# A change to a kernel

A Trainium2 kernel in raw Bass. Each change is traced through the code before it is run; then its result is given, and at the end why.

## The inputs

From the reference program:

~~~python
D_MODEL = 1024
BATCH = 1
SEQ = 256
DEPTH = 2
CTX_LEN = 256
GRID_W = 64
D_FF = 2816
N_MOD = 9
EPS = 1e-6
ROPE_BASE = 10000.0
Q_BLOCK = 128
MLA_HEADS = 8
MLA_NOPE = 64
MLA_ROPE = 32
MLA_V = 64
MLA_Q_LORA = 384
MLA_KV_LORA = 256
CONV_CH = 512
CONV_WIDTH = 31
HEAD_DIM = 64
GQA_HEADS = 8
GQA_KV_HEADS = 2
NA_HEADS = 8
WIN_H = 8
WIN_W = 16
EVEN_KV_COLS = MLA_KV_LORA + MLA_ROPE
EVEN_CONV_OFF = EVEN_KV_COLS + MLA_Q_LORA
EVEN_COLS = EVEN_CONV_OFF + 2 * CONV_CH
GQA_KV_W = GQA_KV_HEADS * HEAD_DIM
GQA_Q_W = GQA_HEADS * HEAD_DIM
NA_W = NA_HEADS * HEAD_DIM
ODD_KV_COLS = 2 * GQA_KV_W + 2 * NA_W
ODD_COLS = ODD_KV_COLS + GQA_Q_W + NA_W
MIX_OUT = MLA_HEADS * MLA_V + CONV_CH
N_HEADS_DIFF = 4
N_HEADS_FOX = 4
N_HEADS_SB = 4
N_HEADS_DSA = 4
N_IDX_HEADS = 8
IDX_DIM = 64
TOPK_MAX = 256
ROPE_THETA = 500000.0
ROPE_DIM = HEAD_DIM // 4
N_BRANCH = 4
NORM_EPS = 1e-6
SUBLN_EPS = 1e-5
W_DIFF = N_HEADS_DIFF * 2 * HEAD_DIM
W_FOX = N_HEADS_FOX * HEAD_DIM
def setup_inputs(seed=0):
    out = dict(first_inputs(seed))
    for name, value in second_inputs(seed + 1).items():
        if name != "x":
            out[name + "_2"] = value
    return out
def setup_inputs(seed=0):
    import zlib
    import numpy as np
    out = dict(_drawn_inputs(seed))
    spreads = {}
    factors = {'l0_ffn1_norm': 8.0,
     'l0_mix_norm': 8.0,
     'l0_mla_q_norm': 8.0,
     'l0_mla_kv_norm': 8.0,
     'l0_mla_q_gain': 8.0,
     'l0_mla_k_gain': 8.0,
     'l0_conv_glu_b': 8.0,
     'l0_conv_dw_b': 6.041,
     'l0_conv_ln_g': 8.0,
     'l0_conv_ln_b': 8.0,
     'l0_ffn2_norm': 8.0,
     'l1_ffn1_norm': 8.0,
     'l1_mix_norm': 8.0,
     'l1_gqa_q_gain': 8.0,
     'l1_gqa_k_gain': 8.0,
     'l1_na_q_gain': 8.0,
     'l1_na_k_gain': 8.0,
     'l1_na_rpb': 26.644,
     'l1_ffn2_norm': 8.0,
     'ffn1_norm_2': 4.103,
     'mix_norm_2': 3.796,
     'lam_q1_2': 24.467,
     'lam_q2_2': 2.931,
     'lam_k2_2': 5.419,
     'diff_gain_2': 64.0,
     'b_gate_2': 64.0,
     'ffn2_norm_2': 5.024,
     'final_norm_2': 8.673}
    for name, (base, spread) in spreads.items():
        noise = np.random.default_rng([zlib.crc32(name.encode()), seed]).standard_normal(out[name].shape)
        drawn = base * np.exp(spread * noise) if base else spread * noise
        out[name] = __import__('jax').numpy.asarray(drawn.astype(out[name].dtype))
    for name, factor in factors.items():
        out[name] = (out[name] * factor).astype(out[name].dtype)
    return out
~~~

## The kernel

This version passes the check below. Parts that the changes do not touch are left out, as marked.

~~~python
from contextlib import ExitStack
import numpy as np
import concourse.bass as bass
from concourse import mybir
F32 = mybir.dt.float32
F32R = mybir.dt.float32r
ACT = mybir.ActivationFunctionType
ALU = mybir.AluOpType
AX = mybir.AxisListType
P = 128
D = 1024
KD = D // P
LAT, CTX = 256, 256
TOK = LAT + CTX
# ... lines 15 to 18 left out
HD = 64
HEADS = 8
MLA_ROPE = 32
GRID_W = 64
WIN_W = 16
RPB_H, RPB_W = 15, 31
CONV_W = 31
PAD = CONV_W // 2
ROPE2 = 16
# ... lines 28 to 31 left out
RING = 4
# ... lines 33 to 35 left out
class Tally:
    def __init__(self, sem):
        self.sem, self.base = sem, 0
    def close(self, n):
        self.base += n
# ... lines 41 to 46 left out
def constant_table():
    parts, rows = {}, {}
    def put(name, a):
        full = np.zeros((P, a.shape[1]), np.float32)
        full[: a.shape[0]] = a
# ... lines 52 to 59 stand in the diff
        r = np.zeros((n, P), np.float32)
        for i in range(0, n, 2):
            r[i + 1, i] = -1.0
# ... lines 63 to 69 stand in the diff
        r[i, ROPE2 // 2 + i] = 1.0
    put("turn16", r)
    t = np.arange(LAT)
    for n in (64, 32):
        q = n // 4
# ... lines 75 to 82 stand in the diff
    put("causal", np.concatenate([np.where(key <= q + P * i, 0.0, MASKED) for i in range(2)], 1).astype(np.float32))
    put("strict", np.concatenate([(q + P * i < key) for i in range(2)], 1).astype(np.float32))
# ... lines 85 to 88 left out
    at, col = {}, 0
    for name, a in parts.items():
        at[name] = (rows[name], col, a.shape[1])
        col += a.shape[1]
    return np.ascontiguousarray(np.concatenate(list(parts.values()), axis=1)), at
def selector():
    return np.repeat(np.eye(4, dtype=np.float32), LAT, axis=1)
def vector_rows():
    rows, at = [], {}
    def put(name, source, n, width=P, layer=None, off=0):
        at[name] = sum(r[2] for r in rows)
        rows.append((source, layer, n, width, off))
    put("c", "c", 8)
    put("c_ctx", "c_ctx", 8)
    for l in (0, 1):
        put(f"mod_b{l}", f"l{l}_mod_b", 72)
        for m in ("ffn1", "mix", "ffn2"):
# ... lines 106 to 115 stand in the diff
    put("ln_b", "l0_conv_ln_b", 4)
    put("dw_w", "l0_conv_dw_w", CONV_W * 4)
# ... lines 118 to 137 left out
def weight_plan(w):
    plan = []
    def add(name, n, load, dmas=1, looped=True):
# ... lines 141 to 144 left out
    def ffn(name, layer, mat_in, mat_out):
        m, o = by_chunk(mat_in), by_chunk(mat_out)
        kh = KF // 2
        for half, tag in enumerate("ab"):
            at = half * kh
# ... lines 150 to 211 left out
def each_unit(engine, first, last, body, looped=True):
    full = (last - first) // RING if looped else 0
# ... lines 214 to 243 left out
    total = k.plan[-1].start + k.plan[-1].n
    @block.sync
    def _(sp):
        load_weights(k, sp, spec.start + RING, min(spec.start + spec.n + RING, total))
def halves(tokens):
    return [(0, slice(0, LAT)), (1, slice(LAT, TOK))][: tokens // LAT]
def one(t, h, rows=slice(None), col=slice(None)):
    if isinstance(h, int):
        return t[rows, h, col]
    return t[rows, bass.ds(h, 1), col].rearrange("p o n -> p (o n)")
def column(t, n, rows=slice(None)):
    return t[rows, cols(n, 1)]
def norm_tokens(k, tokens, gain, shift=None, dst=None):
    x, dst = k.x, k.h if dst is None else dst
    squared, mean, root, scaled = (k.tally(n) for n in ("squared", "mean_done", "root_done", "scaled"))
    T = slice(0, tokens)
# ... lines 260 to 274 left out
        def _(pe):
            for c in range(KD):
                pe.wait_ge(squared.sem, squared.base + c + 1)
                mm = k.nc.tensor.matmul(k.psum[:, 0, T], k.const("ones"), k.mix[:, c, T], start=c == 0, stop=c == KD - 1)
            mm.then_inc(mean.sem, 1)
# ... lines 280 to 293 left out
    T = slice(0, tokens)
# ... lines 295 to 297 left out
        def _(pe):
            def unit(i, c):
                slot = wait_weights(k, pe, spec, i, c)
                for t in range(tiles):
                    for kc in range(chunks):
                        mm = k.nc.tensor.matmul(k.psum[:, 2 * slot + t, T], tile_of(k.slots[slot], kc, t),
                                                source[:, kc, T], start=kc == 0, stop=kc == chunks - 1)
                mm.then_inc(k.unit_done, 1)
            each_unit(pe, 0, spec.n, unit)
# ... lines 307 to 321 left out
def norm_heads(k, src, rows, groups, n, mean, gain, scale=1.0, eps=None):
    squared, mean_done, root, inv, normed = (k.tally(t) for t in ("squared", "mean_done", "root_done", "inverse_done", "normed"))
# ... lines 324 to 338 left out
        def _(pe):
            with pe.Fori(0, groups // 2) as i:
                for u in range(2):
                    pe.wait_ge(squared.sem, i * 2 + (squared.base + u + 1))
                    k.nc.tensor.matmul(k.psum[:, u, N], mean, k.square[R, u, N], start=True, stop=True)\
                        .then_inc(mean_done.sem, 1)
        @block.vector
        def _(dve):
            with dve.Fori(0, groups // 2) as i:
                for u in range(2):
                    dve.wait_ge(root.sem, i * 2 + (root.base + u + 1))
                    k.nc.vector.reciprocal(k.rinvs[R, u, N], k.roots[R, u, N]).then_inc(inv.sem, 1)
                    dve.wait_ge(inv.sem, i * 2 + (inv.base + 2 + u + 1))
                    row = one(src, i * 2 + u, R, N)
                    k.nc.vector.scalar_tensor_tensor(row, row, gain, k.rinvs[R, u, N], ALU.mult, ALU.mult)\
                        .then_inc(normed.sem, 1)
# ... lines 355 to 362 left out
        bank, product = (t[R, u, 0:n * LAT].rearrange("p (g t) -> p g t", g=n) for t in (k.psum, k.square))
        return rows_, bank, product, *(t.unsqueeze(1).broadcast_to([rows, n, LAT]) for t in (cos, sin))
    def each_step(engine, body):
        full = groups // 2
# ... lines 367 to 376 left out
        def _(pe):
            pe.sem_inc(by_sin.sem, 2)
            def step(i, u, n):
                pe.wait_ge(by_sin.sem, i + (by_sin.base + 1))
                for g in range(n):
                    mm = k.nc.tensor.matmul(k.psum[:, u, g * LAT:(g + 1) * LAT], turn, one(src, i * 2 + g, R, N),
                                            start=True, stop=True)
                mm.then_inc(turned.sem, 1)
            each_step(pe, step)
        @block.gpsimd
        def _(pool):
            def step(i, u, n):
                x, _, _, c, _ = operands(i, u, n)
                pool.wait_ge(turned.sem, i + (turned.base + 1))
                k.nc.gpsimd.tensor_tensor(x, x, c, ALU.mult).then_inc(by_cos.sem, 1)
            each_step(pool, step)
        @block.vector
        def _(dve):
            def step(i, u, n):
                x, bank, product, _, s = operands(i, u, n)
                dve.wait_ge(turned.sem, i + (turned.base + 1))
                k.nc.vector.tensor_tensor(product, bank, s, ALU.mult).then_inc(by_sin.sem, 1)
                dve.wait_ge(by_sin.sem, i + (by_sin.base + 3))
                dve.wait_ge(by_cos.sem, i + (by_cos.base + 1))
                k.nc.vector.tensor_tensor(x, x, product, ALU.add).then_inc(rotated.sem, 1)
            each_step(dve, step)
    for t, n in ((turned, steps), (by_cos, steps), (by_sin, steps + 2), (rotated, steps)):
        t.close(n)
def attention(k, pairs, key_tiles, staging, score, value, width, dst, difference=None):
    nc, J = k.nc, 4
    keys = key_tiles * P
# ... lines 408 to 411 left out
    S = [k.psum[:, j, 0:keys] for j in range(J)]
# ... lines 413 to 420 left out
        def _(pool):
            with pool.Fori(0, pairs) as b:
                copies = staging(b)
                for n, (to, of) in enumerate(copies):
                    last = nc.gpsimd.tensor_copy(to, of)
                last.then_inc(t["staged"].sem, 1)
                pool.wait_ge(t["scored"].sem, b * J + (t["scored"].base + J))
# ... lines 428 to 526 left out
    def sb(name, shape):
        return stack.enter_context(k.nc.sbuf_tensor(f"{name}_{k.scope}", shape, F32R))
# ... lines 529 to 531 left out
    k.rows = [k.roots[:, 1, 0:tokens], k.rinvs[:, 1, 0:tokens]]
    return stack
def half_ffn(k, tokens, name, layer, gain, shift, gate):
    nc, T = k.nc, slice(0, tokens)
# ... lines 536 to 538 left out
    first, total = specs[0].start, sum(s.n for s in specs)
# ... lines 540 to 559 left out
    with ffn_buffers(k, tokens, depth), nc.Block() as block:
        total_units = k.plan[-1].start + k.plan[-1].n
        @block.sync
        def _(sp):
            load_weights(k, sp, first + RING, min(first + total + RING, total_units))
# ... lines 565 to 569 left out
                nc.scalar.activation(k.square[:, c % 2, T], k.x[:, c, T], ACT.Square).then_inc(t["squared"].sem, 1)
# ... lines 571 to 601 left out
                pe.wait_ge(t["squared"].sem, t["squared"].base + c + 1)
                nc.tensor.matmul(k.psum[:, 0, T], k.const("ones"), k.square[:, c % 2, T], start=c == 0, stop=c == KD - 1)\
# ... lines 604 to 638 left out
        def _(dve):
# ... lines 640 to 651 left out
            for c in range(KD):
# ... lines 653 to 655 left out
                for cond, part in parts_of_tokens:
                    row, high = k.rows[c % 2][:, part], k.normed[0][:, c, part].bitcast(F32)
                    if shift is None:
                        last = nc.vector.tensor_tensor(k.normed[1][:, c, part], row, high, ALU.subtract)
                    else:
                        last = nc.vector.scalar_tensor_tensor(k.normed[1][:, c, part], row, shift(c, cond), high,
# ... lines 662 to 665 left out
            for s, spec in enumerate(specs):
# ... lines 667 to 676 left out
                def unit_out(i, c, spec=spec):
# ... lines 678 to 680 left out
                    for cond, part in (halves(tokens) if callable(gate) else [(0, T)]):
                        row = one(k.x, chunk, col=part)
                        last = nc.vector.scalar_tensor_tensor(row, k.psum[:, 2 * slot, part],
# ... lines 684 to 695 left out
    tiles = (k.n_rows + P - 1) // P
    rows = k.arena[:, 4 * D:4 * D + tiles * P].rearrange("p (t n) -> p t n", t=tiles)
    loads = []
    for name, (source, layer, n, width, off) in zip(k.vec_at, k.vec_rows):
        src = w[source] if layer is None else w[source][layer:layer + 1]
# ... lines 701 to 716 left out
            nc.vector.memset(rows, 0.0).then_inc(t["cleared"].sem, 1)
            nc.vector.memset(k.eps[:, :], EPS).then_inc(t["cleared"].sem, 1)
            nc.vector.memset(k.eps5[:, :], 1e-5).then_inc(t["cleared"].sem, 1)
            nc.vector.memset(k.half_pi[:, :], float(np.pi / 2)).then_inc(t["cleared"].sem, 1)
# ... lines 721 to 726 left out
        def _(sp):
            sp.dma_start(tokens[:, 0:2, :], w["x"][0].rearrange("(t p) n -> p t n", p=P)).then_inc(t["tokens_landed"].sem, 16)
            sp.dma_start(tokens[:, 2:4, :], w["ctx"][0].rearrange("(t p) n -> p t n", p=P)).then_inc(t["tokens_landed"].sem, 16)
            sp.dma_start(k.consts[:, :], w["constants"]).then_inc(t["consts_landed"].sem, 16)
            load_weights(k, sp, 0, RING)
        @block.scalar
        def _(act):
            act.wait_ge(t["cleared"].sem, 1)
# ... lines 735 to 760 left out
def conditioning(k, l):
# ... lines 762 to 765 left out
    rows = [k.square[0:2, 0, n * 256:(n + 1) * 256] for n in range(2)] + [k.roots[0:2, 0, n * 256:(n + 1) * 256] for n in range(2)]
    with nc.Block() as block:
# ... lines 768 to 789 left out
        def _(dve):
# ... lines 791 to 807 left out
            for m, name in enumerate(("ffn1", "mix", "ffn2")):
                gain = k.vec_at[f"{name}_{l}"]
# ... lines 810 to 831 left out
def ending(k, out):
    nc = k.nc
    turned, placed, stored = (k.tally(n) for n in ("tokens_turned", "tokens_placed", "stored"))
    rows = k.arena[:, 0:2 * D].rearrange("p (t n) -> p t n", t=2)
    with nc.Block() as block:
        @block.tensor
        def _(pe):
            for tt in range(2):
                for c in range(KD):
                    mm = nc.tensor.transpose(k.psum[:, 2 * tt + c // 4, (c % 4) * P:(c % 4 + 1) * P],
                                             k.h[:, c, tt * P:(tt + 1) * P], k.const("ident"))
                    if c % 4 == 3:
                        mm.then_inc(turned.sem, 1)
        @block.vector
        def _(dve):
            for n in range(4):
                dve.wait_ge(turned.sem, turned.base + n + 1)
                nc.vector.tensor_copy(rows[:, n // 2, (n % 2) * BANK:(n % 2 + 1) * BANK], k.psum[:, n, :])\
                    .then_inc(placed.sem, 1)
        @block.sync
        def _(sp):
            for n in range(4):
                sp.wait_ge(placed.sem, placed.base + n + 1)
                sp.dma_start(out[0][(n // 2) * P:(n // 2 + 1) * P, (n % 2) * BANK:(n % 2 + 1) * BANK],
                             rows[:, n // 2, (n % 2) * BANK:(n % 2 + 1) * BANK]).then_inc(stored.sem, 16)
# ... lines 857 to 865 stand in the diff
    sums = [k.side[:, at:at + TOK] for at in (4 * 2 * (LAT + 2 * PAD), 4 * 2 * (LAT + 2 * PAD) + TOK)]
    sums += [k.mix[:, c, :] for c in (6, 7)]
    n_conv = 4
    with nc.Block() as block:
        stream_ahead(k, block, spec)
        @block.gpsimd
# ... lines 872 to 877 stand in the diff
                slot = wait_weights(k, pe, spec, 0, c)
# ... lines 879 to 898 left out
        def _(dve):
            dve.wait_ge(cleared.sem, cleared.base + 2)
            for c in range(spec.n):
                slot = wait_product(k, dve, spec, 0, c)
                dve.wait_ge(first.sem, first.base + c + 1)
                if c >= n_conv:
# ... lines 905 to 907 left out
                    continue
                nc.vector.scalar_tensor_tensor(
# ... lines 910 to 931 stand in the diff
            for chunks, rows, _ in groups:
                for c in chunks:
                    nc.scalar.activation(k.h[0:rows, c, :], k.mix[0:rows, c, :], ACT.Square).then_inc(squared.sem, 1)
            for g, (chunks, rows, _) in enumerate(groups):
                act.wait_ge(mean.sem, mean.base + g + 1)
                if g == 2:
                    act.wait_ge(inv.sem, inv.base + 1)
                nc.scalar.activation(k.roots[0:rows, g % 2, :], k.psum[0:rows, g, :], ACT.Sqrt, bias=k.eps[0:rows, 0:1],
                                     scale=1.0 / (rows * len(chunks)))\
                    .then_inc(root.sem, 1)
        @block.tensor
        def _(pe):
            done = 0
            for g, (chunks, rows, _) in enumerate(groups):
                for n, c in enumerate(chunks):
                    done += 1
                    pe.wait_ge(squared.sem, squared.base + done)
                    mm = nc.tensor.matmul(k.psum[0:rows, g, :], k.const("ones")[0:rows, 0:rows], k.h[0:rows, c, :],
                                          start=n == 0, stop=n == len(chunks) - 1)
                mm.then_inc(mean.sem, 1)
        @block.vector
        def _(dve):
            for g, (chunks, rows, gain) in enumerate(groups):
                dve.wait_ge(root.sem, root.base + g + 1)
# ... lines 956 to 965 stand in the diff
        stream_ahead(k, block, spec)
# ... lines 967 to 972 stand in the diff
            def free_bank():
# ... lines 974 to 977 left out
            for pair in range(HEADS // 2):
                bank = free_bank()
# ... lines 980 to 984 left out
            for tt in range(4):
                bank = free_bank()
# ... lines 987 to 992 left out
            for h in range(HEADS):
                bank = free_bank()
# ... lines 995 to 1000 left out
        def _(dve):
            for n in range(HEADS // 2 + 4 + HEADS):
                dve.wait_ge(item.sem, item.base + n + 1)
# ... lines 1004 to 1033 stand in the diff
    done = k.tally("derived")
    with k.nc.Block() as block:
        @block.vector
        def _(dve):
            for name in names:
                c = column(k.vec, k.vec_at[name])
                k.nc.vector.tensor_scalar(c, c, scale, None, ALU.mult).then_inc(done.sem, 1)
    done.close(len(names))
def convolution(k, acc):
    nc, C = k.nc, 4
    t = {n: k.tally(n) for n in ("mean_done", "centred", "squared", "root_done", "inverse_done", "normed")}
    dst = [k.mix[:, 4 + c, :] for c in range(C)]
    with nc.Block() as block:
# ... lines 1047 to 1058 left out
        def _(pe):
            for c in range(C):
                mm = nc.tensor.matmul(k.psum[:, 0, :], k.const("mean512"), acc[c], start=c == 0, stop=c == C - 1)
            mm.then_inc(t["mean_done"].sem, 1)
            for c in range(C):
                pe.wait_ge(t["squared"].sem, t["squared"].base + c + 1)
                mm = nc.tensor.matmul(k.psum[:, 1, :], k.const("mean512"), k.h[:, c, :], start=c == 0, stop=c == C - 1)
            mm.then_inc(t["mean_done"].sem, 1)
        @block.scalar
        def _(act):
            for c in range(C):
                act.wait_ge(t["centred"].sem, t["centred"].base + c + 1)
                nc.scalar.activation(k.h[:, c, :], acc[c], ACT.Square).then_inc(t["squared"].sem, 1)
            act.wait_ge(t["mean_done"].sem, t["mean_done"].base + 2)
            nc.scalar.activation(k.root[:, :], k.psum[:, 1, :], ACT.Sqrt, bias=k.eps[:, 0:1]).then_inc(t["root_done"].sem, 1)
# ... lines 1074 to 1076 left out
    for name, n in dict(mean_done=2, centred=C, squared=C, root_done=1, inverse_done=1, normed=C).items():
        t[name].close(n)
def odd_mixer(k, w):
# ... lines 1080 to 1086 stand in the diff
    spec = k.spec("in1")
    first, landed, masked = k.tally("first_bank_out"), k.tally("bias_landed"), k.tally("bias_masked")
# ... lines 1089 to 1094 stand in the diff
                slot = wait_weights(k, pe, spec, 0, c)
# ... lines 1096 to 1102 left out
                if c in (0, 3, 4):
                    n = P if c == 0 else 256
                    for tt in range(4):
                        at = k.psum[:, 2 * slot + 1, tt * P:(tt + 1) * P] if c == 0 else \
# ... lines 1107 to 1111 left out
        def place(engine, copy, bank, c):
            slot = (spec.start + c) % RING
            src = k.psum[:, 2 * slot + bank, :]
            if c == 0 and bank == 1:
                return copy(k.v_shared[:, :, :], src.rearrange("p (t e) -> p t e", t=4))
            if c in (3, 4):
                return copy(k.v[:, 2 * bank:2 * bank + 2, (c - 3) * 256:(c - 2) * 256], src.rearrange("p (t e) -> p t e", t=2))
# ... lines 1119 to 1125 stand in the diff
            for r in range(rows):
                for j in range(rows):
                    src = bass.AP(w["l1_na_rpb"].tensor, (j - r + RPB_H // 2) * RPB_W + RPB_W // 2 - GRID_W + 1,
                                  [[1, GRID_W], [RPB_H * RPB_W, HEADS], [1, GRID_W]])
                    dst = bias[(r % 2) * GRID_W:(r % 2 + 1) * GRID_W, r // 2, :, j * GRID_W:(j + 1) * GRID_W]
                    act.dma_start(dst, src).then_inc(landed.sem, 16)
            for c in range(spec.n):
                wait_product(k, act, spec, 0, c)
                place(act, lambda o, i: nc.scalar.activation(o, i, ACT.Copy), 0, c).then_inc(first.sem, 1)
# ... lines 1135 to 1146 left out
    scaled_gains(k, HD ** -0.5, ["gqa_q", "na_q"])
    for src, n, T, gain in ((ck, 2, TOK, "gqa_k"), (nk, HEADS, TOK, "na_k"), (cq, HEADS, LAT, "gqa_q"), (nq, HEADS, LAT, "na_q")):
# ... lines 1149 to 1166 stand in the diff
    step, done = k.tally("angle_step"), k.tally("table_done")
    R = slice(0, ROPE2)
    ang, turns, low = k.square[R, 0, 0:LAT], k.square[R, 1, 0:LAT], k.roots[R, 0, 0:LAT]
# ... lines 1170 to 1174 left out
    with nc.Block() as block:
        @block.vector
        def _(dve):
            n = [0]
            def chained(ins):
# ... lines 1180 to 1185 stand in the diff
            chained(nc.vector.tensor_scalar(turns, turns, -magic, None, ALU.add))
# ... lines 1187 to 1191 left out
        def _(act):
            act.wait_ge(step.sem, step.base + 8)
            nc.scalar.activation(low, ang, ACT.Abs).then_inc(done.sem, 1)
            nc.scalar.activation(k.sin2, ang, ACT.Sin).then_inc(done.sem, 1)
            act.wait_ge(done.sem, done.base + 1)
            nc.scalar.activation(k.cos2, low, ACT.Sin, scale=-1.0, bias=k.half_pi[R, 0:1]).then_inc(done.sem, 1)
# ... lines 1198 to 1200 left out
HEAD_AT = dict(aq=0, ak=8, dq=16, dk=20, iq=24, ik=32, bq=33, bk=37, cq=41, ck=45)
N_HEADS2 = 49
SCALED_UNITS = (0, 1, 4, 8, 10)
def project_heads(k, l):
    nc, spec = k.nc, k.spec(f"in_b{l}")
    first = k.tally("first_bank_out")
    T = slice(0, LAT)
    n_qk, n_v = len(QK_COLUMNS), len(V_COLUMNS)
# ... lines 1209 to 1214 stand in the diff
                slot = wait_weights(k, pe, spec, 0, c)
# ... lines 1216 to 1232 left out
        def head_of(c):
            return 4 * c if c < 8 else HEAD_AT["bq"] + 4 * (c - 8)
        @block.scalar
        def _(act):
            for c in range(spec.n):
                slot = wait_product(k, act, spec, 0, c)
# ... lines 1239 to 1250 stand in the diff
        @block.vector
        def _(dve):
            for c in range(spec.n):
                slot = wait_product(k, dve, spec, 0, c)
                dve.wait_ge(first.sem, first.base + c + 1)
# ... lines 1256 to 1262 stand in the diff
                else:
                    last = nc.vector.tensor_copy(k.index_weight, bank[:, 0:16])
# ... lines 1265 to 1292 left out
        def _(act):
            nc.scalar.activation(mag, k.forget, ACT.Abs).then_inc(t["magnitude"].sem, 1)
            act.wait_ge(t["magnitude"].sem, t["magnitude"].base + 1)
            nc.scalar.activation(mag, mag, ACT.Exp, scale=-1.0).then_inc(t["exp_done"].sem, 1)
            act.wait_ge(t["dots"].sem, t["dots"].base + 2)
            nc.scalar.activation(k.lam_exp[:, 0:2], k.lam_exp[:, 0:2], ACT.Exp).then_inc(t["lambda_exp"].sem, 1)
            act.wait_ge(t["exp_done"].sem, t["exp_done"].base + 1)
            nc.scalar.activation(mag, mag, ACT.Ln, bias=1.0).then_inc(t["log_done"].sem, 1)
        @block.sync
        def _(sp):
            sp.dma_start(k.sel, k.selector).then_inc(t["selector_landed"].sem, 16)
# ... lines 1304 to 1321 left out
        def _(act):
            for n in range(2 * n_pairs):
                act.wait_ge(t["scored"].sem, t["scored"].base + n + 1)
                if n >= 2:
                    act.wait_ge(t["summed"].sem, t["summed"].base + 2 * (n - 1))
                nc.scalar.activation(k.square[:, n % 2, :], k.psum[:, n, :], ACT.Relu).then_inc(t["rectified"].sem, 1)
# ... lines 1328 to 1370 left out
        _, _, weights = buf(h)
# ... lines 1372 to 1394 left out
                nc.tensor.matmul(bank[:, 0:LAT], k.const("ones"), kept[:, LAT:TOK], start=False, stop=True)
# ... lines 1396 to 1455 left out
def merge_branches(k, l):
    nc, spec = k.nc, k.spec(f"merge_b{l}")
    T = slice(0, LAT)
# ... lines 1459 to 1463 left out
    with nc.Block() as block:
# ... lines 1465 to 1481 left out
        def _(act):
            def unit(i, c):
                slot = wait_product(k, act, spec, i, c)
                act.wait_ge(k.banks_free, i * RING + (RING + spec.start + c - 1))
                for n, (gate, _, _) in enumerate(parts[c % 2]):
                    at = i * (RING // 2) + (bias + gate * KD + c // 2)
# ... lines 1488 to 1493 left out
        def _(dve):
            def unit(i, c):
# ... lines 1496 to 1501 left out
                if c % 2 == 0:
                    nc.vector.tensor_tensor(row, tmp[:, 0:LAT], tmp[:, LAT:TOK], ALU.add).then_inc(k.banks_free, 1)
                else:
                    nc.vector.tensor_tensor(row, row, tmp[:, 0:LAT], ALU.add).then_inc(summed.sem, 1)
                    dve.wait_ge(summed.sem, i * (RING // 2) + (summed.base + c // 2 + 1))
                    nc.vector.tensor_tensor(row, row, tmp[:, LAT:TOK], ALU.add).then_inc(k.banks_free, 1)
            each_unit(dve, 0, spec.n, unit)
    opened.close(spec.n), product.close(spec.n), summed.close(spec.n // 2)
def hybrid_mixer(k, l):
# ... lines 1511 to 1522 stand in the diff
    attention(k, 4, 2, queries("aq"), score, lambda b, hh, kt: k.va[:, kt, bass.ds(b * P, P)], P,
              lambda b: one(k.mix, b, col=slice(0, LAT)), difference=k.minus_lam)
    scaled_gains(k, 1.0 - lambda_init(l), [f"diff{l}"])
    norm_heads(k, k.mix, P, 4, LAT, k.const("ones"), column(k.vec, k.vec_at[f"diff{l}"]), scale=1.0 / P, eps=k.eps5)
    def score(ps, b, hh, qt):
# ... lines 1528 to 1530 left out
        return nc.tensor.matmul(ps, k.const("ones")[0:4, :], one(k.minus_cum, b * 2 + hh), start=False, stop=True)
# ... lines 1532 to 1535 left out
    def score(ps, b, hh, qt):
        logits(ps, "dq", hh, qt, b * 2 + (HEAD_AT["dk"] + hh))
        return nc.tensor.matmul(ps, k.const("ident"), k.chosen[:, qt, :], start=False, stop=True)
    attention(k, 2, 2, queries("dq"), score, lambda b, hh, kt: k.dv[:, kt, bass.ds(b * P + hh * HD, HD)], HD,
              lambda b: one(k.mix, b, col=slice(LAT, TOK)))
# ... lines 1541 to 1547 stand in the diff
    k.dv = k.v_shared[:, :, :].rearrange("p a b -> p (a b)").rearrange("p (t e) -> p t e", t=2)
    at = [0]
# ... lines 1550 to 1556 left out
    k.chosen, k.score = side(P, 2, LAT), side(P, 2, LAT)
    k.best, k.index_weight = side(P, 2, 8), side(P, 16)
    k.lam_exp, k.minus_lam = side(P, 2), side(P, 1)
def second_block(k, w):
    k.cos2, k.sin2 = k.r_stage[0:ROPE2, 0, :], k.r_stage[0:ROPE2, 1, :]
    k.selector = w["selector"].rearrange("j (h t) -> j h t", h=4)
    rope_tables(k)
    for l in (0, 1):
        for m in ("ffn1", "mix", "ffn2"):
            at_gain = k.vec_at[f"{m}_b{l}"]
            gain = lambda c, cond, at_gain=at_gain: column(k.vec, at_gain + c)
# ... lines 1568 to 1574 left out
def mixer_buffers(k):
    stack = ExitStack()
    k.scope += 1
    def sb(name, shape):
        return stack.enter_context(k.nc.sbuf_tensor(f"{name}_{k.scope}", shape, F32))
    k.h, k.mix = sb("h", [P, KD, TOK]), sb("mix", [P, KD, TOK])
    k.arena = sb("arena", [P, 12800])
# ... lines 1582 to 1587 left out
def program(nc, w, out):
    rows, vec_at = vector_rows()
    _, const_at = constant_table()
    with ExitStack() as ctx:
        def sb(name, shape, dt=F32):
            return ctx.enter_context(nc.sbuf_tensor(name, shape, dt))
# ... lines 1594 to 1600 left out
        k.vec_rows, k.vec_at, k.n_rows = rows, vec_at, sum(r[2] for r in rows)
# ... lines 1602 to 1607 stand in the diff
        k.mod = sb("mod", [P, N_MOD * KD, 2])
        k.gain, k.gate = sb("gain", [P, 3, KD, 2]), sb("gate", [P, 2, KD, 2])
        k.lam = sb("lam", [P, 2, 4, HD])
# ... lines 1611 to 1617 stand in the diff
        k.psum = ctx.enter_context(nc.psum_tensor("psum", [P, 8, BANK], F32))
# ... lines 1619 to 1655 left out
~~~

## The check

Each version is built for the chip and then run in the instruction-level simulator with its race detector on. The run must end, and the outputs must be finite and agree with the reference within bounds. A version can fail by a data race, a semaphore race, a deadlock, NaN or inf, wrong values, a read of memory that it has not written, or a refusal by the build. The simulator fills memory that was never written with NaN and refuses most reads of bytes that still belong to an earlier tile.

## Change 1, to the kernel above

~~~diff
--- before.py
+++ after.py
@@ -52,8 +52,11 @@
         parts[name] = full
         rows[name] = a.shape[0]
     put("ident", np.eye(P, dtype=np.float32))
-    for n in (512, 64, 32):
+    for n in (512, 64):
         put(f"mean{n}", np.full((min(n, P), P), 1.0 / n, np.float32))
+    mean = np.zeros((P, P), np.float32)
+    mean[:HD, :HD], mean[HD:HD + MLA_ROPE, HD:HD + MLA_ROPE] = 1.0 / HD, 1.0 / MLA_ROPE
+    put("mean96", mean)
     put("ones", np.ones((P, P), np.float32))
     put("later", np.tril(np.ones((P, P), np.float32), -1))
     def pairs(n):
@@ -63,7 +66,9 @@
             r[i, i + 1] = 1.0
         return r
     put("turn64", pairs(64))
-    put("turn32", pairs(32))
+    turn = np.zeros((P, P), np.float32)
+    turn[HD:HD + MLA_ROPE, HD:HD + MLA_ROPE] = pairs(MLA_ROPE)[:, 0:MLA_ROPE]
+    put("turn96", turn)
     r = np.zeros((ROPE2, P), np.float32)
     for i in range(ROPE2 // 2):
         r[ROPE2 // 2 + i, i] = -1.0
@@ -75,8 +80,11 @@
         inv = (np.float32(10000.0) ** (-np.arange(q, dtype=np.float32) / np.float32(q))).astype(np.float32)
         ang = np.concatenate([(t // GRID_W).astype(np.float32)[:, None] * inv,
                               (t % GRID_W).astype(np.float32)[:, None] * inv], axis=1)
-        put(f"cos{n}", np.repeat(np.cos(ang), 2, axis=1).T.astype(np.float32))
-        put(f"sin{n}", np.repeat(np.sin(ang), 2, axis=1).T.astype(np.float32))
+        at, name = (0, "64") if n == 64 else (HD, "96")
+        cos, sin = np.ones((P, LAT), np.float32), np.zeros((P, LAT), np.float32)
+        cos[at:at + n], sin[at:at + n] = np.repeat(np.cos(ang), 2, axis=1).T, np.repeat(np.sin(ang), 2, axis=1).T
+        put(f"cos{name}", cos)
+        put(f"sin{name}", sin)
     f = (np.float32(500000.0) ** (-np.arange(0, ROPE2, 2, dtype=np.float32) / np.float32(ROPE2))).astype(np.float32)
     put("freq", np.concatenate([f, f])[:, None])
     q, key = np.arange(P)[:, None], np.arange(LAT)[None, :]
@@ -106,10 +114,8 @@
             put(f"{m}_{l}", f"l{l}_{m}_norm", 8)
     put("q_norm", "l0_mla_q_norm", 3)
     put("kv_norm", "l0_mla_kv_norm", 2)
-    put("qg_nope", "l0_mla_q_gain", 1, 64)
-    put("qg_rope", "l0_mla_q_gain", 1, 32, off=64)
-    put("kg_nope", "l0_mla_k_gain", 1, 64)
-    put("kg_rope", "l0_mla_k_gain", 1, 32, off=64)
+    put("mla_q", "l0_mla_q_gain", 1, HD + MLA_ROPE)
+    put("mla_k", "l0_mla_k_gain", 1, HD + MLA_ROPE)
     put("glu_b", "l0_conv_glu_b", 8)
     put("dw_b", "l0_conv_dw_b", 4)
     put("ln_g", "l0_conv_ln_g", 4)
@@ -857,9 +863,8 @@
             sp.wait_ge(stored.sem, 64)
 def even_mixer(k):
     nc = k.nc
-    qn = k.arena[0:HD, 0:HEADS * TOK].rearrange("p (h t) -> p h t", h=HEADS)
-    kn = k.arena[0:HD, HEADS * TOK:2 * HEADS * TOK].rearrange("p (h t) -> p h t", h=HEADS)
-    qr = k.arena[0:MLA_ROPE, 2 * HEADS * TOK:2 * HEADS * TOK + 9 * TOK].rearrange("p (h t) -> p h t", h=9)
+    qn, kn = (k.arena[:, n * HEADS * TOK:(n + 1) * HEADS * TOK].rearrange("p (h t) -> p h t", h=HEADS) for n in range(2))
+    width = HD + MLA_ROPE
     ypad = k.side[:, 0:4 * 2 * (LAT + 2 * PAD)].rearrange("p (c s t) -> p c s t", c=4, s=2)
     spec = k.spec("in0")
     first, cleared, taps = k.tally("first_bank_out"), k.tally("cleared"), k.tally("tap_done")
@@ -872,6 +877,8 @@
         def _(pool):
             nc.gpsimd.memset(ypad[:, :, :, 0:PAD], 0.0).then_inc(cleared.sem, 1)
             nc.gpsimd.memset(ypad[:, :, :, PAD + LAT:], 0.0).then_inc(cleared.sem, 1)
+            pool.wait_ge(cleared.sem, cleared.base + 2)
+            nc.gpsimd.memset(k.arena[width:P, 0:2 * HEADS * TOK], 0.0)
         @block.tensor
         def _(pe):
             for c in range(spec.n):
@@ -910,22 +917,27 @@
                     ypad[:, c, :, PAD:PAD + LAT], k.psum[:, 2 * slot, :].rearrange("p (s t) -> p s t", s=2),
                     column(k.vec, k.vec_at["glu_b"] + c), k.square[:, c % 2, :].rearrange("p (s t) -> p s t", s=2),
                     ALU.add, ALU.mult).then_inc(k.banks_free, 1)
+                if c % 2 == 0:
+                    continue
                 dve.wait_ge(k.banks_free, RING + spec.start + c + 1)
-                total, w = sums[c].rearrange("p (s t) -> p s t", s=2), k.vec_at["dw_w"] + c
-                nc.vector.tensor_scalar(total, ypad[:, c, :, 0:LAT], column(k.vec, w), column(k.vec, k.vec_at["dw_b"] + c),
-                                        ALU.mult, ALU.add).then_inc(taps.sem, 1)
+                two = [(sums[n].rearrange("p (s t) -> p s t", s=2), ypad[:, n], n, k.vec_at["dw_w"] + n) for n in (c - 1, c)]
+                base = taps.base + (c - 1) * CONV_W
+                for total, y, n, w in two:
+                    nc.vector.tensor_scalar(total, y[:, :, 0:LAT], column(k.vec, w), column(k.vec, k.vec_at["dw_b"] + n),
+                                            ALU.mult, ALU.add).then_inc(taps.sem, 1)
                 per_round = 5
                 with dve.Fori(0, (CONV_W - 1) // per_round) as i:
                     for u in range(1, per_round + 1):
-                        dve.wait_ge(taps.sem, i * per_round + (taps.base + c * CONV_W + u))
-                        nc.vector.scalar_tensor_tensor(total, ypad[:, c, :, bass.ds(i * per_round + u, LAT)],
-                                                       column(k.vec, i * (per_round * n_conv) + (w + u * n_conv)), total,
-                                                       ALU.mult, ALU.add).then_inc(taps.sem, 1)
+                        for m, (total, y, n, w) in enumerate(two):
+                            dve.wait_ge(taps.sem, i * (2 * per_round) + (base + 2 * u + m - 1))
+                            nc.vector.scalar_tensor_tensor(total, y[:, :, bass.ds(i * per_round + u, LAT)],
+                                                           column(k.vec, i * (per_round * n_conv) + (w + u * n_conv)), total,
+                                                           ALU.mult, ALU.add).then_inc(taps.sem, 1)
     first.close(spec.n)
     cleared.close(2)
     taps.close(n_conv * CONV_W)
     squared, mean, root, inv = (k.tally(n) for n in ("squared", "mean_done", "root_done", "inverse_done"))
-    groups = [([0, 1], P, "kv_norm"), ([2, 3, 4], P, "q_norm"), ([5], MLA_ROPE, "kg_rope")]
+    groups = [([0, 1], P, "kv_norm"), ([2, 3, 4], P, "q_norm")]
     with nc.Block() as block:
         @block.scalar
         def _(act):
@@ -956,10 +968,9 @@
                 nc.vector.reciprocal(k.rinvs[0:rows, g % 2, :], k.roots[0:rows, g % 2, :]).then_inc(inv.sem, 1)
                 dve.wait_ge(inv.sem, inv.base + g + 1)
                 for n, c in enumerate(chunks):
-                    dst = qr[:, 8, :] if g == 2 else k.mix[0:rows, c, :]
-                    nc.vector.scalar_tensor_tensor(dst, k.mix[0:rows, c, :], column(k.vec, k.vec_at[gain] + n, slice(0, rows)),
+                    nc.vector.scalar_tensor_tensor(k.mix[0:rows, c, :], k.mix[0:rows, c, :], column(k.vec, k.vec_at[gain] + n, slice(0, rows)),
                                                    k.rinvs[0:rows, g % 2, :], ALU.mult, ALU.mult)
-    squared.close(6), mean.close(3), root.close(3), inv.close(3)
+    squared.close(5), mean.close(2), root.close(2), inv.close(2)
     spec = k.spec("heads0")
     item, out = k.tally("item_done"), k.tally("item_out")
     with nc.Block() as block:
@@ -967,6 +978,10 @@
         slots = [(spec.start + c) % RING for c in range(2)]
         uk, uv = (k.slots[slots[0]][:, n * 1024:(n + 1) * 1024].rearrange("p (k n) -> p k n", k=2) for n in range(2))
         uq = k.slots[slots[1]][:, 0:2304].rearrange("p (k h e) -> p k h e", k=3, h=HEADS)
+        @block.scalar
+        def _(act):
+            for h in range(HEADS):
+                nc.scalar.activation(kn[HD:width, h, :], k.mix[0:MLA_ROPE, 5, :], ACT.Copy)
         @block.tensor
         def _(pe):
             n = 0
@@ -1004,30 +1019,26 @@
                 bank = k.psum[:, n % 8, :]
                 if n < 4:
                     for hh in range(2):
-                        last = nc.vector.tensor_copy(kn[:, 2 * n + hh, :], bank[hh * HD:(hh + 1) * HD])
+                        last = nc.vector.tensor_copy(kn[0:HD, 2 * n + hh, :], bank[hh * HD:(hh + 1) * HD])
                 elif n < 8:
                     last = nc.vector.tensor_copy(k.v[:, n - 4, :], bank)
                 else:
-                    nc.vector.tensor_copy(qn[:, n - 8, :], bank[0:HD])
-                    last = nc.vector.tensor_copy(qr[:, n - 8, :], bank[HD:HD + MLA_ROPE])
+                    last = nc.vector.tensor_copy(qn[0:width, n - 8, :], bank[0:width])
                 last.then_inc(out.sem, 1)
             dve.sem_inc(k.unit_done, 2)
             dve.sem_inc(k.banks_free, 2)
     item.close(16), out.close(16)
-    scaled_gains(k, (HD + MLA_ROPE) ** -0.5, ["qg_nope", "qg_rope"])
-    norm_heads(k, kn, HD, HEADS, TOK, k.const("mean64"), column(k.vec, k.vec_at["kg_nope"], slice(0, HD)))
-    norm_heads(k, qn, HD, HEADS, TOK, k.const("mean64"), column(k.vec, k.vec_at["qg_nope"], slice(0, HD)))
-    norm_heads(k, qr, MLA_ROPE, HEADS, TOK, k.const("mean32"), column(k.vec, k.vec_at["qg_rope"], slice(0, MLA_ROPE)))
-    rotate_heads(k, qr, MLA_ROPE, 9, k.const("turn32"), k.const("cos32"), k.const("sin32"))
+    scaled_gains(k, width ** -0.5, ["mla_q"])
+    for heads, gain in ((kn, "mla_k"), (qn, "mla_q")):
+        norm_heads(k, heads, P, HEADS, TOK, k.const("mean96"), column(k.vec, k.vec_at[gain]))
+    both = k.arena[:, 0:2 * HEADS * TOK].rearrange("p (h t) -> p h t", h=2 * HEADS)
+    rotate_heads(k, both, P, 2 * HEADS, k.const("turn96"), k.const("cos96"), k.const("sin96"))
     convolution(k, sums)
     for queries, keys, tile0, tiles in ((slice(0, LAT), slice(0, TOK), 0, 4), (slice(LAT, TOK), slice(LAT, TOK), 2, 2)):
         def score(ps, b, hh, qt, keys=keys):
             tile = slice(qt * P, (qt + 1) * P)
-            nc.tensor.matmul(ps, k.q_stage[0:HD, hh, tile], one(kn, b * 2 + hh, col=keys), start=True, stop=False)
-            return nc.tensor.matmul(ps, k.r_stage[0:MLA_ROPE, hh, tile], qr[:, 8, keys], start=False, stop=True)
-        attention(k, HEADS // 2, tiles,
-                  lambda b: [(k.q_stage[0:HD], qn[:, bass.ds(b * 2, 2), queries]),
-                             (k.r_stage[0:MLA_ROPE], qr[:, bass.ds(b * 2, 2), queries])],
+            return nc.tensor.matmul(ps, k.q_stage[:, hh, tile], one(kn, b * 2 + hh, col=keys), start=True, stop=True)
+        attention(k, HEADS // 2, tiles, lambda b: [(k.q_stage[:, :, :], qn[:, bass.ds(b * 2, 2), queries])],
                   score, lambda b, hh, kt: k.v[:, tile0 + kt, bass.ds(b * P + hh * HD, HD)], HD,
                   lambda b: one(k.mix, b, col=queries))
 def scaled_gains(k, scale, names):
@@ -1080,7 +1091,7 @@
     nc = k.nc
     A = k.arena
     def heads(at, n, t):
-        return A[0:HD, at:at + n * t].rearrange("p (h t) -> p h t", h=n)
+        return A[:, at:at + n * t].rearrange("p (h t) -> p h t", h=n)
     ck, nk = heads(0, 2, TOK), heads(2 * TOK, HEADS, TOK)
     cq, nq = heads(10 * TOK, HEADS, LAT), heads(14 * TOK, HEADS, LAT)
     bias = k.side[:, 0:2 * HEADS * LAT].rearrange("p (q h k) -> p q h k", q=2, h=HEADS)
@@ -1089,6 +1100,9 @@
     rows = LAT // GRID_W
     with nc.Block() as block:
         stream_ahead(k, block, spec)
+        @block.gpsimd
+        def _(pool):
+            nc.gpsimd.memset(A[HD:P, 0:18 * TOK], 0.0)
         @block.tensor
         def _(pe):
             for c in range(spec.n):
@@ -1119,7 +1133,7 @@
             to, h, T = {0: (ck, 0, TOK), 1: (nk, 0, TOK), 2: (nk, 4, TOK), 5: (cq, 0, LAT), 6: (cq, 4, LAT),
                         7: (nq, 0, LAT), 8: (nq, 4, LAT)}[c]
             for hh in range(2):
-                last = copy(to[:, h + 2 * bank + hh, :], src[hh * HD:(hh + 1) * HD, 0:T])
+                last = copy(to[0:HD, h + 2 * bank + hh, :], src[hh * HD:(hh + 1) * HD, 0:T])
             return last
         @block.scalar
         def _(act):
@@ -1149,18 +1163,18 @@
         if T == LAT:
             src = src.rearrange("p (a b) t -> p a (b t)", b=2)
             n //= 2
-        norm_heads(k, src, HD, n, TOK, k.const("mean64"), column(k.vec, k.vec_at[gain], slice(0, HD)))
-    rotate_heads(k, ck, HD, 2, k.const("turn64"), k.const("cos64"), k.const("sin64"))
-    rotate_heads(k, cq, HD, HEADS, k.const("turn64"), k.const("cos64"), k.const("sin64"))
+        norm_heads(k, src, P, n, TOK, k.full("mean64"), column(k.vec, k.vec_at[gain]))
+    rotate_heads(k, ck, P, 2, k.full("turn64"), k.const("cos64"), k.const("sin64"))
+    rotate_heads(k, cq, P, HEADS, k.full("turn64"), k.const("cos64"), k.const("sin64"))
     for g in range(2):
         def score(ps, b, hh, qt, g=g):
-            return nc.tensor.matmul(ps, k.q_stage[0:HD, hh, qt * P:(qt + 1) * P], ck[:, g, :], start=True, stop=True)
-        attention(k, 2, 4, lambda b: [(k.q_stage[0:HD], cq[:, bass.ds(b * 2 + 4 * g, 2), :])], score,
+            return nc.tensor.matmul(ps, k.q_stage[:, hh, qt * P:(qt + 1) * P], ck[:, g, :], start=True, stop=True)
+        attention(k, 2, 4, lambda b: [(k.q_stage[:, :, :], cq[:, bass.ds(b * 2 + 4 * g, 2), :])], score,
                   lambda b, hh, kt: k.v_shared[:, kt, g * HD:(g + 1) * HD], HD, lambda b: one(k.mix, b + 2 * g, col=slice(0, LAT)))
     def score(ps, b, hh, qt):
-        nc.tensor.matmul(ps, k.q_stage[0:HD, hh, qt * P:(qt + 1) * P], one(nk, b * 2 + hh), start=True, stop=False)
+        nc.tensor.matmul(ps, k.q_stage[:, hh, qt * P:(qt + 1) * P], one(nk, b * 2 + hh), start=True, stop=False)
         return nc.tensor.matmul(ps[:, 0:LAT], k.const("flip"), one(bias[:, qt], b * 2 + hh), start=False, stop=True)
-    attention(k, HEADS // 2, 4, lambda b: [(k.q_stage[0:HD], nq[:, bass.ds(b * 2, 2), :])], score,
+    attention(k, HEADS // 2, 4, lambda b: [(k.q_stage[:, :, :], nq[:, bass.ds(b * 2, 2), :])], score,
               lambda b, hh, kt: k.v[:, kt, bass.ds(b * P + hh * HD, HD)], HD, lambda b: one(k.mix, b + 4, col=slice(0, LAT)))
 def rope_tables(k):
     nc = k.nc
@@ -1180,6 +1194,8 @@
                 n[0] += 1
                 ins.then_inc(step.sem, 1)
                 dve.wait_ge(step.sem, step.base + n[0])
+            nc.vector.memset(k.r_stage[:, 0, :], 1.0)
+            nc.vector.memset(k.r_stage[:, 1, :], 0.0)
             chained(nc.vector.tensor_copy(ang, k.positions[:, :]))
             chained(nc.vector.tensor_scalar(ang, ang, k.const("freq")[:, 0:1], None, ALU.mult))
             chained(nc.vector.tensor_scalar(turns, ang, float(1 / two_pi), magic, ALU.mult, ALU.add))
@@ -1209,6 +1225,9 @@
     values = [k.va[:, :, 0:256], k.va[:, :, 256:512], k.bv, k.cv, k.dv]
     with nc.Block() as block:
         stream_ahead(k, block, spec)
+        @block.gpsimd
+        def _(pool):
+            nc.gpsimd.memset(k.arena[HD:P, 0:N_HEADS2 * LAT], 0.0)
         @block.tensor
         def _(pe):
             for c in range(spec.n):
@@ -1239,12 +1258,12 @@
                 bank = k.psum[:, 2 * slot]
                 if c < n_qk:
                     for hh in range(2):
-                        last = nc.scalar.activation(k.heads[:, head_of(c) + hh, :], bank[hh * HD:(hh + 1) * HD, T], ACT.Copy,
+                        last = nc.scalar.activation(k.heads[0:HD, head_of(c) + hh, :], bank[hh * HD:(hh + 1) * HD, T], ACT.Copy,
                                                     scale=HD ** -0.5 if c in SCALED_UNITS else 1.0)
                 elif c < n_qk + n_v:
                     last = nc.scalar.activation(values[c - n_qk][:, 0], bank[:, T], ACT.Copy)
                 else:
-                    nc.scalar.activation(k.heads[:, HEAD_AT["ik"], :], bank[0:HD, T], ACT.Copy)
+                    nc.scalar.activation(k.heads[0:HD, HEAD_AT["ik"], :], bank[0:HD, T], ACT.Copy)
                     last = nc.scalar.activation(k.forget, bank[0:4, LAT:TOK], ACT.Identity,
                                                 bias=column(k.vec, k.vec_at[f"fgt{l}"], slice(0, 4)))
                 last.then_inc(first.sem, 1)
@@ -1256,7 +1275,7 @@
                 bank = k.psum[:, 2 * slot + 1]
                 if c < n_qk:
                     for hh in range(2):
-                        last = nc.vector.tensor_scalar(k.heads[:, head_of(c) + 2 + hh, :], bank[hh * HD:(hh + 1) * HD, T],
+                        last = nc.vector.tensor_scalar(k.heads[0:HD, head_of(c) + 2 + hh, :], bank[hh * HD:(hh + 1) * HD, T],
                                                        HD ** -0.5 if c in SCALED_UNITS else 1.0, None, ALU.mult)
                 elif c < n_qk + n_v:
                     last = nc.vector.tensor_copy(values[c - n_qk][:, 1], bank[:, T])
@@ -1511,12 +1530,12 @@
     nc = k.nc
     causal = [k.const("causal")[:, qt * LAT:(qt + 1) * LAT] for qt in range(2)]
     project_heads(k, l)
-    rotate_heads(k, k.heads, ROPE2, HEAD_AT["ik"] + 1, k.const("turn16"), k.cos2, k.sin2)
+    rotate_heads(k, k.heads, P, HEAD_AT["ik"] + 1, k.full("turn16"), k.r_stage[:, 0, :], k.r_stage[:, 1, :])
     log_sigmoids(k, l)
     def logits(ps, q, hh, qt, key_head, last=False):
-        return nc.tensor.matmul(ps, k.q_stage[0:HD, hh, qt * P:(qt + 1) * P], one(k.heads, key_head), start=True, stop=last)
+        return nc.tensor.matmul(ps, k.q_stage[:, hh, qt * P:(qt + 1) * P], one(k.heads, key_head), start=True, stop=last)
     def queries(name):
-        return lambda b: [(k.q_stage[0:HD], k.heads[:, bass.ds(b * 2 + HEAD_AT[name], 2), :])]
+        return lambda b: [(k.q_stage[:, :, :], k.heads[:, bass.ds(b * 2 + HEAD_AT[name], 2), :])]
     def score(ps, b, hh, qt):
         logits(ps, "aq", hh, qt, b * 2 + (HEAD_AT["ak"] + hh))
         return nc.tensor.matmul(ps, k.const("ident"), causal[qt], start=False, stop=True)
@@ -1541,7 +1560,7 @@
     merge_branches(k, l)
     add_product(k, k.spec(f"out_b{l}"), LAT, k.merged, KD, wide_lhs, 2, 1.0)
 def second_buffers(k):
-    k.heads = k.arena[0:HD, 0:N_HEADS2 * LAT].rearrange("p (h t) -> p h t", h=N_HEADS2)
+    k.heads = k.arena[:, 0:N_HEADS2 * LAT].rearrange("p (h t) -> p h t", h=N_HEADS2)
     k.merged = k.arena[:, 0:KD * LAT].rearrange("p (c t) -> p c t", c=KD)
     k.va = k.v[:, 0:2, :]
     k.bv, k.cv = (k.v[:, n, :].rearrange("p (t e) -> p t e", t=2) for n in (2, 3))
@@ -1602,6 +1621,7 @@
         n_const = sum(n for _, _, n in const_at.values())
         k.consts = sb("consts", [P, n_const])
         k.const = lambda name: k.consts[0:const_at[name][0], const_at[name][1]:const_at[name][1] + const_at[name][2]]
+        k.full = lambda name: k.consts[:, const_at[name][1]:const_at[name][1] + const_at[name][2]]
         k.vec = sb("vec", [P, 4 * P])
         k.eps, k.eps5, k.half_pi = sb("eps", [P, 1]), sb("eps5", [P, 1]), sb("half_pi", [P, 1])
         k.cond = sb("cond", [P, KD, 2])
@@ -1611,7 +1631,7 @@
         k.positions = sb("positions", [ROPE2, LAT], mybir.dt.int32)
         k.x = sb("x", [P, KD, TOK])
         k.slots = [sb(f"weights{s}", [P, SLOT]) for s in range(RING)]
-        k.q_stage, k.r_stage = sb("q_stage", [HD, 2, LAT]), sb("r_stage", [MLA_ROPE, 2, LAT])
+        k.q_stage, k.r_stage = sb("q_stage", [P, 2, LAT]), sb("r_stage", [P, 2, LAT])
         k.negmax, k.rowsum, k.inverse = sb("negmax", [P, 4]), sb("rowsum", [P, 4]), sb("inverse", [P, 8])
         k.square, k.roots, k.rinvs = sb("square", [P, 2, TOK]), sb("roots", [P, 2, TOK]), sb("rinvs", [P, 2, TOK])
         k.root, k.rinv = k.roots[:, 0, :], k.rinvs[:, 0, :]
~~~

### Trace

1. Hunks in order.
- constant_table: `mean32` and `turn32` give way to block matrices `mean96` and `turn96`; cos and sin tables become 128 rows, padded with 1 and 0.
- vector_rows: four gain rows become `mla_q` and `mla_k`, width 96.
- even_mixer: `qn` and `kn` span 128 partitions; `qr` is removed.
- First block: GpSimd waits on `cleared`, then memsets `arena[96:128, 0:8192]`.
- Convolution: chunks run in pairs, with new `taps` arithmetic.
- Norm groups go from 3 to 2; the closes become 5, 2, 2, 2.
- `heads0` block: ScalarE copies `mix[0:32, 5]` into `kn[64:96, h]`; VectorE writes `kn[0:64]` and `qn[0:96]`.
- `norm_heads` and `rotate_heads` run on P rows; the score is one matmul with K=128.
- odd_mixer: heads on 128 partitions, GpSimd memset of `A[64:128, 0:9216]`, `k.full` constants.
- rope_tables: two VectorE memsets of `r_stage`.
- project_heads: GpSimd memset of `arena[64:128, 0:12544]`; copies go to `[0:HD]`.
- hybrid_mixer rotates P rows with `r_stage` as cos and sin; `k.full` is added; `q_stage` and `r_stage` grow to P partitions.

2. Memsets and their neighbours on GpSimd. In even_mixer the arena memset follows `pool.wait_ge(cleared.sem, cleared.base + 2)` and touches no `ypad` bytes; `cleared.close(2)` matches two increments. The three arena memsets carry no `then_inc`. Are they ordered before their first readers? Every reader is in a later block. The code already relies on block ends: the norm-group `scalar_tensor_tensor` into `k.mix` has no increment and is read in the next block. The block-end mechanism itself is not printed. Within each block the other arena writers use partitions 0:64 (odd_mixer, project_heads) or are absent (even_mixer first block), so the bytes are disjoint. Extents 8192, 9216 and 12544 lie inside 12800 columns; start partitions 96 and 64 are quadrant starts.

3. Convolution counts. CONV_W=31, per_round=5, six trips. For c=1, `base = taps.base`; the two first taps raise the count to base+2. Trip 0, u=1, m=0 waits base+1, the first tap of chunk 0; m=1 waits base+2. These ops raise base+3 and base+4. At u=2, m=0 waits base+3, the previous write of its own `total`. Trip 3, u=2, m=1 waits 30+4=base+34, and the previous write of chunk 1 (tap 16) is increment 2+2·16=34. Last trip, u=5, m=1 waits 50+10=base+60, then the count ends at base+62. For c=3, base is taps.base+62 and the end is 124 = `n_conv * CONV_W`. Each wait names the writer of the same `total`.

4. Is `ypad[:, c-1]` complete? `dve.wait_ge(k.banks_free, RING + spec.start + c + 1)` needs the increments of units c-1 and c, both from the gating ops, so both writes have completed. `sums[2]` and `sums[3]` are `mix[:, 6]` and `mix[:, 7]`, as before. The tap weight index `w + u * n_conv` is unchanged per chunk.

5. Norm groups. Five chunks are squared, with two means, roots and inverses, matching the closes. The `g == 2` wait on `inv` never fires, and with two groups `roots[:, 0]` and `roots[:, 1]` are each written once, so nothing needed it.

6. ScalarE copy into `kn[64:96, h]`. The source `mix[0:32, 5]` is written in the first block and was read by the old third group; its writing lines are left out. The eight destinations are different columns, and VectorE writes `kn[0:64]` only. Source at partition 0 and destination at 64 are both quadrant starts with 32 partitions. Whether line 966's `stream_ahead` uses ScalarE: the printed part defines only `@block.sync`. The queries `bank[0:width]` are the rows that the two old copies read together.

7. Arithmetic on 128 rows. `mean96` gives rows 0:64 the nope mean, rows 64:96 the rope mean and rows 96:128 zero. The activation that forms the root in `norm_heads` is left out; it takes an `eps`, and with it the root of 0+eps is finite, so 0·gain·rinv is 0. The gain column past row 96 comes from `rows`, cleared by `nc.vector.memset(rows, 0.0)`. The scale `width ** -0.5` covers both query parts. `turn96` is zero outside the rope block, with cos 1 and sin 0 there, so nope rows pass unchanged. Sixteen groups give eight steps. Rows 96:128 add zero to the score. In odd_mixer, `full("mean64")` has zero rows past 64, so every output row receives the mean of rows 0:64 and the zero rows stay zero.

8. hybrid rotation. `full("turn16")` is zero beyond the 16×16 block; rows 16:128 meet cos 1 and sin 0. Other readers of `k.heads` (stick-breaking and indexer code) are left out; they now receive 128 rows, and a matmul there pairing them with a 64-row operand cannot be checked from the printed lines.

9. The two `r_stage` memsets in rope_tables. They write `r_stage[:, 0, :]` and `r_stage[:, 1, :]` on VectorE with no `then_inc`. ScalarE later writes `k.sin2 = r_stage[0:16, 1, :]` and `k.cos2 = r_stage[0:16, 0, :]`, the same bytes, in the same block, after `act.wait_ge(step.sem, step.base + 8)`. Is that write-after-write ordered? The step increments sit on later VectorE instructions, starting with `chained(nc.vector.tensor_copy(ang, ...))`. The Trainium skill, in "PSUM — Partial Sum Buffer", states that the VectorE queue is strict FIFO and that an update attached to an engine instruction fires on that instruction's completion; it states completion in program order only for matmuls. The Trainium skill, in "VectorE: DVE Perf Modes", warns that consecutive VectorE ops without a semaphore overlap, and also reports that one intervening VectorE op removes the stale read. Here eight chained ops, each followed by a wait, lie between the memsets and ScalarE's release.

10. Evidence inside the kernel for trailing increments: GpSimd staging uses `last.then_inc(t["staged"].sem, 1)` for several copies, and the VectorE `heads0` loop puts `last.then_inc(out.sem, 1)` after two copies. These show the kernel's convention that a later instruction's increment covers earlier ones on that engine, but do not prove it. What orders the memsets is the chain: they are issued ahead of eight instructions on the in-order queue, each of which completes before the next issues, and ScalarE waits for the eighth. The memsets write different halves and do not touch `ang`, `turns` or `low`. Earlier readers of `r_stage` are gone.

11. Space. `q_stage` and `r_stage` keep their per-partition size. Constants keep their column count: `mean96` and `turn96` replace tables of 128 columns each. Vector rows fall by two.

12. Weighing. The counts of steps 3 to 5 agree, the padding rows are written before use, and the arithmetic reproduces the split form. No certain fault appears in the printed lines. The riskiest new access is ScalarE's write of `k.sin2` and `k.cos2` over the un-signalled memsets, closed by `act.wait_ge(step.sem, step.base + 8)` behind the chained VectorE ops; a detector that does not credit that chain would report a data race. The unseen readers of `k.heads` come second. The forecast is a pass.

Verdict before the run: it passes the check (chance of passing: 62 in 100).

### Result

The version passed the check.

## Why change 1 passed

A near version failed with a data race:

~~~text
RaceCondition: Serialization hazard (Pool instruction with Q7 core 6 writing SBUF partitions 96-111 then Pool instruction with Q7 core 0 writing SBUF partitions 96-111): the earlier instruction is Pool instruction #6 and engine Pool is only synchronized with Pool instructions through #4 when the current instruction issues; two Q7 cores both reading, or both writing, the same 16 SBUF partitions at the same time can corrupt data and hang the Pool engine (seen on trn2 hardware). Make the Pool engine wait for the earlier instruction's completion before it issues the current one.
Earlier instruction:
[cut]
~~~

From that version to this one:

~~~diff
--- before.py
+++ after.py
@@ -878,4 +878,5 @@
             nc.gpsimd.memset(ypad[:, :, :, 0:PAD], 0.0).then_inc(cleared.sem, 1)
             nc.gpsimd.memset(ypad[:, :, :, PAD + LAT:], 0.0).then_inc(cleared.sem, 1)
+            pool.wait_ge(cleared.sem, cleared.base + 2)
             nc.gpsimd.memset(k.arena[width:P, 0:2 * HEADS * TOK], 0.0)
         @block.tensor
~~~

The place nearest to breaking is the new `nc.gpsimd.memset(k.arena[width:P, 0:2 * HEADS * TOK], 0.0)`, with `width` = 64 + 32 = 96.

The deciding rule comes from the message: two Q7 cores must not write the same 16 partitions at once, whatever bytes they touch. Cores count from the operand's start partition. The `ypad` memsets start at partition 0, so core 6 writes 96-111. The arena memset starts at 96, so core 0 writes 96-111. That is the pair of cores in the message. The earlier instruction, Pool #6, is likely the second `ypad` memset; its text is cut.

The Trainium skill, in "GPSIMD Engine Reference", states that consecutive Pool instructions are no barrier between cores: each core starts the next instruction once its own share is done. The hazard is real on trn2.

`pool.wait_ge(cleared.sem, cleared.base + 2)` holds the arena memset until both `ypad` memsets, one increment each, have completed. The two `ypad` memsets need no wait between them, because both start at partition 0, each core keeps its own partitions, and they write different columns (`0:PAD` and `PAD + LAT:`).

The memsets from partition 64 in `odd_mixer` and `project_heads` have no printed Pool neighbour in their blocks. They are likely protected by the block boundary, whose mechanism is not printed.

The trace in hindsight. Step 2 quoted the deciding wait but closed on "touches no `ypad` bytes". That is true and beside the point: the hazard is shared partitions under different cores, and the trace never tested it. Step 12 therefore ranked the `r_stage` memsets as riskiest and omitted this one.

One false statement, step 10: staging increments once "for several copies". After the change every printed staging list holds one copy; the two-copy list was removed.

The counts 34, 60, 62, 124 and the extents 8192, 9216, 12544 recount correctly.

Steps 2, 6, 7 and 8 rested on left-out lines, and so did the eight chained ops of steps 9 and 10, of which four are printed. The pass settles, for the checker only, the `r_stage` ordering of step 9 and the unseen readers of `k.heads`.

To carry over. When a change adds a GpSimd instruction whose operand starts at a different partition than the preceding GpSimd instruction's, count the Q7 cores from each start partition. If different cores both write, or both read, the same 16 partitions, look for a wait on the earlier instruction's completion, even when the bytes are disjoint.
